# A change to a kernel

A Trainium2 kernel in raw Bass. Each change is traced through the code before it is run; then its result is given, and at the end why.

## The inputs

From the reference program:

~~~python
D_MODEL = 1024
BATCH = 1
SEQ = 256
DEPTH = 1
SSD_HEADS = 16
SSD_HEAD_DIM = 64
SSD_INNER = SSD_HEADS * SSD_HEAD_DIM
SSD_GROUPS = 2
SSD_STATE = 128
SSD_CONV = 4
SSD_CHUNK = 128
CONV_CH = SSD_INNER + 2 * SSD_GROUPS * SSD_STATE
SB_HEADS = 8
SB_HEAD_DIM = 64
SB_INNER = SB_HEADS * SB_HEAD_DIM
SB_BLOCK = 128
N_BRANCH = 2
MEM_LEN = 256
XA_HEADS = 4
XA_HEAD_DIM = 128
XA_INNER = XA_HEADS * XA_HEAD_DIM
N_EXPERTS = 32
TOP_K = 4
D_FF = D_MODEL
SWIGLU_LIMIT = 7.0
SWIGLU_ALPHA = 1.702
MOE_BLOCK = 256
EPS = 1e-6
SPLIT_Z = SSD_INNER
SPLIT_XBC = SPLIT_Z + CONV_CH
SPLIT_DT = SPLIT_XBC + SSD_HEADS
SPLIT_Q = SPLIT_DT + SB_INNER
SPLIT_K = SPLIT_Q + SB_INNER
SPLIT_V = SPLIT_K + SB_INNER
N_IN = SPLIT_V + N_BRANCH * D_MODEL
kernel_name = "hybrid_ssd_stickbreak_moe_block"
~~~

The reference program's inputs, by name, type and shape:

~~~text
x: float32 [1, 256, 1024]
mem: float32 [1, 256, 1024]
g_mix: float32 [1, 1024]
w_in: float32 [1, 1024, 6160]
conv_w: float32 [1, 4, 1536]
conv_b: float32 [1, 1536]
dt_bias: float32 [1, 16]
a_log: float32 [1, 16]
d_skip: float32 [1, 16]
g_ssd: float32 [1, 1024]
w_ssd_out: float32 [1, 1024, 1024]
w_sb_out: float32 [1, 512, 1024]
w_out: float32 [1, 1024, 1024]
g_xattn: float32 [1, 1024]
g_mem: float32 [1, 1024]
w_xq: float32 [1, 1024, 512]
w_xkv: float32 [1, 1024, 1024]
w_xo: float32 [1, 512, 1024]
g_moe: float32 [1, 1024]
w_router: float32 [1, 1024, 32]
b_router: float32 [1, 32]
w_gu: float32 [1, 32, 1024, 2048]
b_gu: float32 [1, 32, 2048]
w_down: float32 [1, 32, 1024, 1024]
b_down: float32 [1, 32, 1024]
g_final: float32 [1024]
~~~

## The kernel

This version passes the check below. Parts that the changes do not touch are left out, as marked.

~~~python
from contextlib import ExitStack
import numpy as np
import concourse.bass as bass
from concourse import mybir
F32 = mybir.dt.float32
F32R = mybir.dt.float32r
BF16 = mybir.dt.bfloat16
U32 = mybir.dt.uint32
I32 = mybir.dt.int32
ALU = mybir.AluOpType
ACT = mybir.ActivationFunctionType
AX = mybir.AxisListType
P = 128
D = 1024
T = 256
TB = T // P
KD = D // P
# ... lines 18 to 20 left out
NCB = (D + 2 * GRP * NST) // P
# ... lines 22 to 26 left out
COL_Z, COL_XBC = 0, D
# ... lines 28 to 34 left out
SW = 512
# ... lines 36 to 46 left out
def stripes():
    s = [("xbc", "w_in", COL_XBC + SW * i, KD, "channel", "act") for i in range(3)]
    s += [("q", "w_in", COL_Q, KD, "channel", "act"), ("k", "w_in", COL_K, KD, "channel", "act"),
          ("v", "w_in", COL_V, KD, "token", "act")]
    s += [("z", "w_in", COL_Z + SW * i, KD, "token", "act") for i in range(2)]
    s += [("gate", "w_in", COL_G + SW * i, KD, "token", "act") for i in range(4)]
    for i in range(2):
        s += [("ssd_out", "w_ssd_out", SW * i, KD, "token", "dve"),
              ("sb_out", "w_sb_out", SW * i, SB_IN // P, "token", "dve")]
    s += [("xk", "w_xkv", 0, KD, "channel", "act")]
    s += [("out", "w_out", SW * i, KD, "token", "dve") for i in range(2)]
    s += [("xv", "w_xkv", H_XA * DX, KD, "token", "act")]
    s += [("xq", "w_xq", 0, KD, "channel", "act")]
    s += [("xo", "w_xo", SW * i, H_XA * DX // P, "token", "dve") for i in range(2)]
    return s
STRIPES = stripes()
FIRST = {}
for _n, _s in enumerate(STRIPES):
    FIRST.setdefault(_s[0], _n)
CHUNKS = [(n, c) for n, st in enumerate(STRIPES) for c in range(st[3] // 4)]
CHUNKS.remove((FIRST["xv"], 1))
CHUNKS.insert(CHUNKS.index((FIRST["xq"], 1)) + 1, (FIRST["xv"], 1))
CHUNK_AT = {c: i for i, c in enumerate(CHUNKS)}
FRONT_CH = len(CHUNKS)
EMPTIED = sorted(range(len(STRIPES)), key=lambda n: CHUNK_AT[(n, STRIPES[n][3] // 4 - 1)])
def emptied(n):
    if STRIPES[n][0] == "xbc":
        return "conv", 4 * (n + 1)
    before = EMPTIED[:EMPTIED.index(n) + 1]
    return STRIPES[n][5], sum(STRIPES[i][5] == STRIPES[n][5] and STRIPES[i][0] != "xbc" for i in before)
def products_done(n):
    return CHUNK_AT[(n, STRIPES[n][3] // 4 - 1)] + 1
SPLIT = 3
KT = 4
RING_SPLIT = RING - 2 * SPLIT - 1
LO_DVE = 2
LAST_RAW = FRONT_CH - RING_SPLIT
X_SLOT, HALF_SLOT = RING_SPLIT, RING_SPLIT + 1
def slot(m):
    return m % RING_SPLIT
def filled(m):
    return 16 * sum(slot(i) == slot(m) for i in range(m + 1))
LO_HALF = KT // 2
def lo_tile(m, k):
    if m == 0:
        return ("dve", k + 1) if k < LO_HALF else ("pool", k - LO_HALF + 1)
    if m < LO_DVE:
        return "dve", KT * m - LO_HALF + k + 1
    return "pool", LO_HALF + KT * (m - LO_DVE) + k + 1
def lo_counts(m):
    return dict(lo_tile(m, k) for k in range(KT))
def lo_count(m):
    return lo_tile(m, KT - 1)
def hi_count(m, k):
    return k + 1 if m == 0 else KT + m
def halves_pair(m):
    return (HALF_SLOT + 2 * (m % SPLIT)) // 2
QUADS = 5
RING_QUADS = RING // 4
KV_QUAD, SPARE_QUAD = RING_QUADS, RING_QUADS + 1
QUAD_ORDER = [KV_QUAD, 0, 1, 2, SPARE_QUAD]
STEP_PR = BODY * EXP_PR
assert (LAST_RAW % RING_SPLIT, RING_SPLIT, X_SLOT) == (2, 5, 5)
assert STEP_PR % OLD_PAIRS == 0
assert PAIRS == 2 * QUADS and halves_pair(FRONT_CH - 3) == 3 and halves_pair(FRONT_CH - 1) == 5
DN_PR = EXP_PR - GU_PR
MAIN_PR = NE * EXP_PR
def gu_at(n, c):
    return c if n == 0 else n * EXP_PR - DN_PR + c
def dn_at(n, c):
    return (n + 1) * EXP_PR - DN_PR + GU_PR + c if n < NE - 1 else MAIN_PR - DN_PR + c
ONCE = PAIRS
GATHERED_IN = {3: (0, 2, 4, 6), **{n: (2 * (n % GE),) for n in range(GE, NE - GE)}}
GATHERS_BY = {n: GE + sum(len(GATHERED_IN.get(i, ())) for i in range(n + 1)) for n in range(NE)}
TURNED_IN = 6
BIASED_IN = (29, 30)
FIN_IN = (28, 29)
EARLY = [(0, 3), (1, 0), (1, 1), (0, 2), (0, 0), (1, 2), (1, 3)]
HALVED = 5 * QUADS
SHIFTED = 2 * HALVED
LAST_WHOLE = MAIN_PR // 2 - 11
def home(m):
    return (m - (ONCE < m < SHIFTED)) % PAIRS
def whole(quad):
    return HALVED <= quad <= LAST_WHOLE
def pair_sem(m):
    return home(m) - home(m) % 2 if whole(m // 2) else home(m)
def pair_filled(m):
    if m == ONCE:
        return 16
    return 16 * sum(i != ONCE and pair_sem(i) == pair_sem(m) and not (whole(i // 2) and i % 2)
                    for i in range(m + 1 if not whole(m // 2) else m - m % 2 + 1))
def last_user(m):
# ... lines 140 to 147 stand in the diff
SQUARED = {"x": 1, "y": 5, "mem": 7, "h1": 8, "h2a": 9, "h2b": 10, "final0": 11, "final1": 12}
ROW_MIX, ROW_XATTN, ROW_MEM, ROW_SSD = 0, KD, 2 * KD, 3 * KD
ROW_CW = 4 * KD
ROW_CB = ROW_CW + CONV * NCB
ROW_FIN = ROW_CB + NCB
ROWS = ROW_FIN + KD
def build(nc, x, mem, g_mix, w_in, conv_w, conv_b, dt_bias, a_log, d_skip, g_ssd, w_ssd_out,
          w_sb_out, w_out, g_xattn, g_mem, w_xq, w_xkv, w_xo, g_moe, w_router, b_router,
          w_gu, b_gu, w_down, b_down, g_final, out):
    mats = {"w_in": w_in[0], "w_xkv": w_xkv[0], "w_ssd_out": w_ssd_out[0], "w_sb_out": w_sb_out[0],
            "w_out": w_out[0], "w_xq": w_xq[0], "w_xo": w_xo[0]}
    ctx = ExitStack()
    with ctx:
        def sb(name, shape, dt=F32):
            return ctx.enter_context(nc.sbuf_tensor(name, shape, dt))
        def sem(name):
            return ctx.enter_context(nc.semaphore(name))
        def aligned():
            return -(-nc.sbuf_base // 32) * 32
        aligned_of = {}
        ring_at = aligned()
        ring = sb("ring", [P, RING, CH])
        h_at = aligned()
        h = sb("h", [P, TB, D])
        nT_at = aligned()
        nT = sb("nT", [P, KD, T])
        once = nc.alloc_sbuf_tensor_at("once", [P, 2, CH], F32, offset=h_at)
        xT_hi = nc.alloc_sbuf_tensor_at("xT_hi", [P, KD, T], F32R, offset=ring_at + RING_SPLIT * CH * 4)
        xT_lo = nc.alloc_sbuf_tensor_at("xT_lo", [P, KD, T], F32R, offset=nT_at)
        w_parts = nc.alloc_sbuf_tensor_at("w_parts", [P, SPLIT, 2, CH], F32R, offset=ring_at + HALF_SLOT * CH * 4)
        w_hi, w_lo = w_parts[:, :, 0, :], w_parts[:, :, 1, :]
        xbuf = sb("xbuf", [P, 3072])
        spare_at = aligned()
        spare = sb("spare", [P, 2, CH])
        xcT_at = aligned()
        xcT = sb("xcT", [P, NCB, T])
        aligned_of["qT"] = aligned()
        qT = sb("qT", [P, H_SB // 2, T])
        spare_quad = nc.alloc_sbuf_tensor_at("spare_quad", [P, 4, CH], F32, offset=spare_at)
        aligned_of["xs"] = aligned()
        xs = sb("xs", [P, TB, D])
        kv_at = aligned()
        kv = sb("kv", [P, CH])
        small = sb("small", [P, CH])
        gates_at = aligned()
        gates = sb("gates", [P, TB, 2 * D])
        xn_at = aligned()
        xn = sb("xn", [P, TB, D])
        kv_quad = nc.alloc_sbuf_tensor_at("kv_quad", [P, 4, CH], F32, offset=kv_at)
        aligned_of["scr"] = aligned()
        scr = sb("scr", [P, 4, 512])
        aligned_of["junk"] = aligned()
        junk_t = sb("junk", [P, 2 * TB * TABW])
        pcol = sb("pcol", [P, ROWS])
        ident = sb("ident", [P, P])
        ones = sb("ones", [P, P])
        u_strict = sb("u_strict", [P, P])
        front_tri = sb("front_tri", [P, 4, P])
        nones, u_incl, l_strict, nl_incl = (front_tri[:, i, :] for i in range(4))
        identx = sb("identx", [P, TABW])
        iota_s = sb("iota_s", [P, SLOTS])
        iota_e = sb("iota_e", [P, NE])
        wr = sb("wr", [P, KD, NE])
        gmoe = sb("gmoe", [P, KD])
        head_rows = sb("head_rows", [P, 3, H_SSD])
        brt = sb("brt", [P, NE])
        ss = sb("ss", [P, 16])
        mhalf = sb("mhalf", [P, 4])
        lg = sb("lg", [P, TB, NE])
        top8 = sb("top8", [P, TB, 8])
        idx8 = sb("idx8", [P, TB, 8], U32)
        idxf = sb("idxf", [P, TB, TOPK])
        g4 = sb("g4", [P, TB, TOPK])
        rsm = sb("rsm", [P, 8])
        xas = sb("xas", [P, 3, 2 * H_XA])
        mask = sb("mask", [P, TB, NE], BF16)
        ones_b = sb("ones_b", [P, P], BF16)
        strict_b = sb("strict_b", [P, P], BF16)
        gate_d = sb("gate_d", [P, TB, NE])
        gateT = sb("gateT", [2 * NE, TB, P])
# ... lines 228 to 240 left out
        kT = kv[:, 0:D].rearrange("p (c t) -> p c t", t=T)
        v = kv[:, D:].rearrange("p (b d) -> p b d", b=TB)
        scr2 = small[:, 0:1024].rearrange("p (a b) -> p a b", a=2)
# ... lines 244 to 248 left out
        z = xbuf[:, 0:TB * D].rearrange("p (b d) -> p b d", b=TB)
        xw = xbuf[:, TB * D:TB * D + D]
        merged = z
# ... lines 252 to 259 left out
        gfac = scr2
# ... lines 261 to 266 left out
        prob = xbuf[:, 0:TB * D].rearrange("p (u m) -> p u m", m=T)
# ... lines 268 to 271 left out
        hn_hi = nc.alloc_sbuf_tensor_at("hn_hi", [P, TB, D], F32R, offset=h_at)
        hn_lo = nc.alloc_sbuf_tensor_at("hn_lo", [P, TB, D], F32R, offset=xn_at)
        bdn = xs[:, 0, 0:SW]
# ... lines 275 to 311 left out
        ps = ctx.enter_context(nc.psum_tensor("ps", [P, 8, 512], F32))
# ... lines 313 to 324 left out
        normed, normed_act, sq_dve = sem("normed"), sem("normed_act"), sem("sq_dve")
# ... lines 326 to 331 left out
        stripe_out = {"act": sem("stripe_out_act"), "dve": sem("stripe_out_dve"), "conv": conv_done}
# ... lines 333 to 343 left out
        sb_lg, sb_log, sb_sp, sb_acc, sb_min, sb_w, sb_wm, sb_o, sb_out = map(
            sem, ("sb_lg", "sb_log", "sb_sp", "sb_acc", "sb_min", "sb_w", "sb_wm", "sb_o", "sb_out"))
# ... lines 346 to 365 left out
        def low_part(eng, ops, name, m, tiles=range(KT)):
            eng.wait_ge(slot_full[slot(m)], filled(m))
            for k in tiles:
                eng.wait_ge(hi_ready, hi_count(m, k))
                c = slice(k * SW, (k + 1) * SW)
# ... lines 371 to 376 left out
        def _(sp_):
# ... lines 378 to 396 left out
            def first_free(q):
# ... lines 398 to 409 left out
                elif r == KV_QUAD:
                    sp_.wait_ge(stripe_out["dve"], emptied(FIRST["sb_out"] + 2)[1])
# ... lines 412 to 421 left out
            for m, (n, c) in enumerate(CHUNKS):
# ... lines 423 to 426 left out
                src = mats[mat][c * 4 * P:(c + 1) * 4 * P, col:col + SW]
# ... lines 428 to 446 left out
                if m == CHUNK_AT[(FIRST["xk"], 1)]:
                    sp_.wait_ge(sb_o, 4)
                    for i in range(4):
                        sp_.dma_start(bgu[quadrant(i), :], b_gu[0, :, i * SW:(i + 1) * SW]).then_inc(moe_in, 16)
                if m == CHUNK_AT[(FIRST["xv"], 0)]:
                    sp_.wait_ge(chunk_used, products_done(FIRST["sb_out"] + 2))
# ... lines 453 to 469 left out
            for n in range(2, NE + 1):
# ... lines 471 to 479 left out
                if n == NE - 3:
                    sp_.wait_ge(chunk_used, FRONT_CH + gu_at(NE - GE - 1, GU_PR))
                    for half in range(2):
                        sp_.dma_start(bdn[quadrant(half), :], b_down[0, :, half * SW:(half + 1) * SW]
# ... lines 484 to 514 left out
        def _(pool):
            def root(name, c0, cols, width, dve_sums=0):
# ... lines 517 to 520 left out
                nc.gpsimd.tensor_scalar(s, s, 1.0 / width, EPS, ALU.mult, ALU.add).then_inc(mean_sq, 1)
# ... lines 522 to 540 left out
            root("x", 0, 2, D, 1)
# ... lines 542 to 545 left out
            nc.gpsimd.tensor_tensor(wr[:], wr[:], gmoe[:].unsqueeze(2).broadcast_to([P, KD, NE]),
                                    ALU.mult).then_inc(wr_ready, 1)
# ... lines 548 to 561 left out
            root("y", 4, 4, D // GRP)
            low_part(pool, nc.gpsimd, "pool", 23)
            root("mem", 2, 2, D)
            for m in range(24, 38):
                low_part(pool, nc.gpsimd, "pool", m)
            root("h1", 8, 2, D, 2)
            for m in range(38, FRONT_CH):
                low_part(pool, nc.gpsimd, "pool", m)
            root("h2a", 10, 1, D)
            root("h2b", 11, 1, D)
            pool.wait_ge(hn_hi_ready, 1)
            nc.gpsimd.tensor_tensor(hn_lo[:], hn2[:], hn_hi[:], ALU.subtract).then_inc(hn_lo_ready, 1)
            root("final0", 12, 1, D)
            root("final1", 13, 1, D)
        N_CONST = 5 + 4 + 2 + 4 * 2
        @block.tensor
        def _(pe):
            mm = nc.tensor.matmul
            xT, memT2, sbT2, oT2 = (xT_hi, xT_lo), (mem_hi, mem_lo), (sb_hi, sb_lo), (o_hi, o_lo)
            def stripe(n, src, parts=(0, 1), tr=None, tiles=None, blocks=range(TB)):
                _, _, _, kt, layout, _ = STRIPES[n]
                b0 = 2 * (n % 2)
                if n >= 2 and parts[0] == 0 and blocks[0] == 0:
                    eng, count = emptied(n - 2)
                    pe.wait_ge(stripe_out[eng], count)
# ... lines 587 to 595 left out
            def low_tile(m, k):
                eng, count = lo_tile(m, k)
                pe.wait_ge(lo_ready[eng], count)
            def pairs(m, src):
                hi, lo = (w[:, m % SPLIT, :].rearrange("p (k n) -> p k n", k=4) for w in (w_hi, w_lo))
                return [(hi, src[0]), (lo, src[0]), (hi, src[1])]
            def channel_products(n, src, c, b0, tiles):
                passes = pairs(CHUNK_AT[(n, c)], src)
                if n == 0:
                    first_products(c, b0, passes)
                    return
                for cb in range(4):
                    if n == FIRST["xq"] and c == 1 and cb == 2:
                        i.then_inc(xq_half, 1)
                    for k in range(4):
                        if cb == 0:
                            if tiles is not None:
                                pe.wait_ge(tiles, 4 * c + k + 1)
                            low_tile(CHUNK_AT[(n, c)], k)
                        for q, (w, a) in enumerate(passes):
                            i = mm(ps[:, b0 + cb // 2, (cb % 2) * T:(cb % 2 + 1) * T],
                                   w[:, k, cb * P:(cb + 1) * P], a[:, 4 * c + k, :],
                                   start=(c == 0 and k == 0 and q == 0 and cb % 2 == 0),
                                   stop=(c == 1 and k == 3 and q == len(passes) - 1), skip_group_check=True)
                i.then_inc(chunk_used, 1)
            def first_products(c, b0, passes):
                m = CHUNK_AT[(0, c)]
                for q in (0, 2, 1):
                    w, a = passes[q]
                    for k in range(4):
                        t = 4 * c + k
                        if q == 0:
                            pe.wait_ge(hi_ready, hi_count(m, k))
                            pe.wait_ge(x_hi_dve if t < 2 else x_hi, t + 1 if t < 2 else t - 1)
                        elif q == 2:
                            pe.wait_ge(x_lo, t + 1)
                        else:
                            low_tile(m, k)
                        for cb in range(4):
                            i = mm(ps[:, b0 + cb // 2, (cb % 2) * T:(cb % 2 + 1) * T],
                                   w[:, k, cb * P:(cb + 1) * P], a[:, t, :],
                                   start=(t == 0 and q == 0 and cb % 2 == 0), stop=(t == KD - 1 and q == 1),
                                   skip_group_check=True)
                i.then_inc(chunk_used, 1)
            def head_products(n, b, passes):
                for q, (w, a) in enumerate(passes):
                    if b == 0 and q == 2:
                        pe.wait_ge(xa_olo, 2)
                    for k in range(4):
                        if b == 0 and q == 0:
                            pe.wait_ge(xa_oout, k // 2 + 1)
                        if b == 0 and q == 1:
                            low_tile(CHUNK_AT[(n, 0)], k)
                        elif b == 0 and q == 0:
                            pe.wait_ge(hi_ready, hi_count(CHUNK_AT[(n, 0)], k))
                        i = mm(ps[:, 2 * (n % 2) + b, :], a[:, k, b * P:(b + 1) * P], w[:, k, :],
                               start=(k == 0 and q == 0), stop=(k == 3 and q == 2))
                return i
            def token_products(n, src, c, b0, tiles, blocks=range(TB), middle=None):
                passes = pairs(CHUNK_AT[(n, c)], src)
                for b in blocks:
                    if n == FIRST["xo"]:
                        i = head_products(n, b, passes)
                        continue
                    for k in range(4):
                        if middle is not None and k == 3:
                            middle()
                        if b == 0:
                            if tiles is not None:
                                pe.wait_ge(tiles, 4 * c + k + 1)
                            low_tile(CHUNK_AT[(n, c)], k)
                        for q, (w, a) in enumerate(passes):
                            i = mm(ps[:, b0 + b, :], a[:, 4 * c + k, b * P:(b + 1) * P], w[:, k, :],
                                   start=(c == 0 and k == 0 and q == 0),
                                   stop=(4 * c + k == STRIPES[n][3] - 1 and q == len(passes) - 1))
                if b == TB - 1:
                    i.then_inc(chunk_used, 1)
                elif n == FIRST["xo"] + 1:
                    i.then_inc(xo_half, 1)
            def transposes(n, src):
# ... lines 676 to 682 stand in the diff
                        i.then_inc(tr_done, 1)
            def pair_transposes(src, quarters):
                for j in quarters:
                    for k in (2 * j, 2 * j + 1):
                        for b in range(TB):
                            i = nc.tensor.transpose(ps[:, K_BANK[j], k % 2 * T + b * P:k % 2 * T + (b + 1) * P],
                                                    src[:, b, k * P:(k + 1) * P], ident[:])
                    i.then_inc(tr_done, 1)
            def ones_products(times, bank=2):
                for _ in range(times):
                    mm(ps[:, bank, 0:P], ones[:], ones[:], start=True, stop=True)
            pe.wait_ge(consts, 2)
            ones_products(WARM[0])
            pe.wait_ge(prm_in, 16 * 7)
            pe.wait_ge(consts, 5)
            nc.tensor.transpose(ps[:, 3, 0:ROWS], prow, ident[0:ROWS, 0:ROWS]).then_inc(pt_done, 1)
            ones_products(WARM[1])
            pe.wait_ge(normed_act, 1)
            pe.wait_ge(normed, NORMED[TR_X])
            pair_transposes(xn, (0, 1, 2, 3))
            for n in range(3):
                stripe(n, xT, tiles=x_lo if n == 0 else None)
            pe.wait_ge(consts, 9)
            pe.wait_ge(dt_hi, 1)
            pe.wait_ge(dt_lo, 1)
            for k in range(KD):
                for q, (w, a) in enumerate(((w_dt_hi, xT_hi), (w_dt_lo, xT_hi), (w_dt_hi, xT_lo))):
                    i = mm(ps[0:H_SSD, 4, 0:T], w[:, k, :], a[:, k, :], start=(k == 0 and q == 0),
                           stop=(k == KD - 1 and q == 2))
            i.then_inc(dt_chan, 1)
            stripe(FIRST["q"], xT, parts=(0,))
            pe.wait_ge(dt_taken, 1)
            for b in range(TB):
                i = nc.tensor.transpose(ps[:, 4, b * H_SSD:(b + 1) * H_SSD], dtT[:, b * P:(b + 1) * P],
                                        ident[0:H_SSD, 0:H_SSD])
            i.then_inc(dt_proj, 1)
            stripe(FIRST["q"], xT, parts=(1,))
            stripe(FIRST["k"], xT)
            pe.wait_ge(da_ready, 1)
            da = dt4[:, 5, :, :].rearrange("p b h -> p (b h)")
            mm(ps[:, 4, 32:64], u_incl, da, start=True, stop=True)
            mm(ps[:, 4, 64:96], l_strict, da, start=True, stop=True).then_inc(cs_done, 1)
            pe.wait_ge(silu_done, 3)
            for b in range(TB):
                for g in range(GRP):
                    i = mm(ps[:, 5, (b * GRP + g) * P:(b * GRP + g + 1) * P], xcT[:, 8 + g, b * P:(b + 1) * P],
                           xcT[:, 10 + g, b * P:(b + 1) * P], start=True, stop=True)
            i.then_inc(cb_done, 1)
            def xs_transposes(half):
                if half:
                    pe.wait_ge(xs_out, 2)
                for b in range(TB):
                    for k in range(4):
                        i = nc.tensor.transpose(ps[:, 6 + b, k * P:(k + 1) * P],
                                                xcT[:, 4 * half + k, b * P:(b + 1) * P], ident[:])
                i.then_inc(xs_tr, 1)
            xs_transposes(0)
            stripe(FIRST["v"], xT, parts=(0,))
            xs_transposes(1)
            pe.wait_ge(cs_exp, 1)
            for g in range(GRP):
                i = nc.tensor.transpose(ps[:, 4, g * P:(g + 1) * P], xcT[:, 8 + g, 0:P], ident[:])
            i.then_inc(xs_tr, 1)
            stripe(FIRST["v"], xT, parts=(1,))
            def seg(j):
                pe.wait_ge(d_ready, j + 1)
                if j >= 2:
                    pe.wait_ge(e_ready, j - 1)
                else:
                    pe.wait_ge(xs_out, 4)
                mm(ps[:, 6 + j % 2, :], l_strict, dfac[:, j % 2, :], start=True, stop=True).then_inc(seg_done, 1)
            def y_diag(j):
                pe.wait_ge(g_ready, j + 1)
                b, q = j // 4, j % 4
                if j == 0:
                    pe.wait_ge(xdt_ready, 1)
                    pe.wait_ge(xs_out, 5)
                if b == 1 and q % 2 == 0:
                    pe.wait_ge(y_taken, q // 2 + 1)
                for i4 in range(4):
# ... lines 763 to 791 left out
            def sb_logits(i):
# ... lines 793 to 797 left out
                else:
                    pe.wait_ge(sb_out, i - 1)
# ... lines 800 to 850 left out
            pe.wait_ge(normed, NORMED[TR_Y])
# ... lines 852 to 854 left out
            pe.wait_ge(sb_out, 4)
# ... lines 856 to 858 left out
            pe.wait_ge(normed, NORMED[TR_MEM])
            pair_transposes(memx, (0, 1, 2, 3))
            stripe(FIRST["sb_out"], sbT2)
            stripe(FIRST["ssd_out"] + 2, xT)
            stripe(FIRST["sb_out"] + 2, sbT2)
            stripe(FIRST["xk"], memT2, parts=(0,), tiles=m_lo)
            pe.wait_ge(m_lo, KD)
            transposes(TR_MERGED, merged)
# ... lines 867 to 869 left out
            pe.wait_ge(stripe_out["dve"], emptied(FIRST["out"])[1])
# ... lines 871 to 873 left out
            pe.wait_ge(stripe_out["dve"], emptied(FIRST["out"] + 1)[1])
            pair_transposes(h, (2, 3))
            stripe(FIRST["xq"], xT, tiles=h_lo)
            for hd in range(H_XA):
                if hd == 0:
                    pe.wait_ge(xq_out, 1)
                elif hd == 2:
                    pe.wait_ge(stripe_out["act"], emptied(FIRST["xq"])[1])
# ... lines 882 to 893 left out
            for hd in range(H_XA):
                if hd == 0:
                    pe.wait_ge(stripe_out["act"], emptied(FIRST["xv"])[1])
# ... lines 897 to 904 left out
            pe.wait_ge(stripe_out[emptied(n - 1)[0]], emptied(n - 1)[1])
# ... lines 906 to 915 left out
            pe.wait_ge(stripe_out["dve"], emptied(n)[1])
# ... lines 917 to 939 left out
            ones_products(WARM[2], 4)
# ... lines 941 to 1165 left out
        def _(act):
            af = nc.scalar.activation
            count = [0]
            def step(ins):
                count[0] += 1
                ins.then_inc(act_step, 1)
                act.wait_ge(act_step, count[0])
# ... lines 1173 to 1189 left out
            def empty(n, func=ACT.Copy, scale=1.0, ahead=True):
# ... lines 1191 to 1200 left out
                else:
                    dst = {"v": lambda: v[:, :, :], "xv": lambda: xv,
                           "z": lambda: z[:, :, i * SW:(i + 1) * SW],
                           "gate": lambda: gates[:, :, i * SW:(i + 1) * SW]}[name]()
                return af(dst, src, func, scale=scale).then_inc(stripe_out["act"], 1)
# ... lines 1206 to 1211 left out
            def first_high(tiles):
                act.wait_ge(slot_full[slot(0)], filled(0))
                for k in tiles:
                    c = slice(k * SW, (k + 1) * SW)
# ... lines 1216 to 1309 left out
            act.wait_ge(stripe_out["act"], emptied(FIRST["z"] + 1)[1])
# ... lines 1311 to 1330 left out
            act.wait_ge(stripe_out["act"], emptied(FIRST["gate"] + 3)[1])
            for half in range(2):
                af(gates[:, half, :], gates[:, half, :], ACT.Sigmoid).then_inc(gate_sig, 1)
            splits_to(28)
            high_tiles(TR_MEM, mem_hi, pcol[:, ROW_MEM:ROW_MEM + KD], (0, 1, 2, 3), m_hi)
# ... lines 1336 to 1347 left out
            act.wait_ge(stripe_out["dve"], emptied(FIRST["out"] + 1)[1])
# ... lines 1349 to 1357 left out
            af(xqT[:, 2:4, :], ps[:, 2 * (n % 2) + 1, :].rearrange("p (c t) -> p c t", t=T), ACT.Copy,
               scale=DX ** -0.5).then_inc(stripe_out["act"], 1)
# ... lines 1360 to 1381 left out
            act.wait_ge(stripe_out["dve"], emptied(FIRST["xo"])[1])
# ... lines 1383 to 1404 left out
            def take_gain(i):
                act.wait_ge(fin_done, i + 1)
                half = slice(i % 2 * SW, (i % 2 + 1) * SW)
# ... lines 1408 to 1445 left out
        def _(dve):
            V = nc.vector
            count = [0]
            def step(ins):
                count[0] += 1
                ins.then_inc(dve_step, 1)
                dve.wait_ge(dve_step, count[0])
            def squares(dst, src, c0):
                V.tensor_tensor_reduce(out=dst[:, 1, :], in0=src[:, 1, :], in1=src[:, 1, :], scale=1.0, scalar=0.0,
                                       op0=ALU.mult, op1=ALU.add,
                                       accum_out=ss[:, c0 + 1:c0 + 2]).then_inc(sq_dve, 1)
            def normalise(dst, src, c0, blocks=(1,)):
                for b in blocks:
                    V.tensor_scalar(dst[:, b], src[:, b], ss[:, c0 + b:c0 + b + 1], None,
                                    ALU.mult).then_inc(normed, 1)
# ... lines 1461 to 1468 left out
            def low_tiles(lo, hi, gain, quarters, high, ready, first=0):
                for j in quarters:
                    dve.wait_ge(high, 2 * (j - first) + 2)
                    for k in (2 * j, 2 * j + 1):
                        V.scalar_tensor_tensor(out=lo[:, k, :], in0=ps[:, K_BANK[j], k % 2 * T:(k % 2 + 1) * T],
                                               scalar=gain[:, k:k + 1], in1=hi[:, k, :], op0=ALU.mult,
                                               op1=ALU.subtract).then_inc(ready, 1)
            dve.wait_ge(tr_done, 1)
            for k in range(2):
                V.tensor_scalar(xT_hi[:, k, :], ps[:, K_BANK[0], k * T:(k + 1) * T], g_mix_k[:, k:k + 1], None,
                                ALU.mult).then_inc(x_hi_dve, 1)
# ... lines 1480 to 1485 left out
            def convolve(c):
                n, cb = c // 4, c % 4
                raw = ps[:, 2 * (n % 2) + cb // 2, (cb % 2) * T:(cb % 2 + 1) * T]
                for tap in range(3):
# ... lines 1490 to 1492 left out
                    i = V.scalar_tensor_tensor(out=xcT[:, c, back:], in0=raw[:, 0:T - back],
                                               scalar=pcol[:, ROW_CW + tap * NCB + c:ROW_CW + tap * NCB + c + 1],
                                               in1=xcT[:, c, back:], op0=ALU.mult, op1=ALU.add)
                    if tap < 2:
                        step(i)
# ... lines 1498 to 1507 left out
            V.tensor_tensor(dt4[:, 0], ps[:, 4, 0:32].rearrange("p (b h) -> p b h", b=TB), per_head(0),
                            ALU.add).then_inc(dt_raw, 1)
            dve.wait_ge(dt_raw, 1)
            V.scalar_tensor_tensor(out=dt4[:, 1], in0=dt4[:, 0], scalar=-1.0, in1=dt4[:, 0],
                                   op0=ALU.mult, op1=ALU.max).then_inc(dt_raw, 1)
            dve.wait_ge(dt_log, 1)
            step(V.scalar_tensor_tensor(out=dt4[:, 4], in0=dt4[:, 0], scalar=0.0, in1=dt4[:, 3],
                                        op0=ALU.max, op1=ALU.add))
            dve.wait_ge(a_ready, 1)
            V.scalar_tensor_tensor(out=dt4[:, 5], in0=dt4[:, 4], scalar=-1.0, in1=per_head(1),
                                   op0=ALU.mult, op1=ALU.mult).then_inc(da_ready, 1)
            dve.wait_ge(da_ready, 1)
            def d_factor(j):
# ... lines 1521 to 1523 left out
                V.tensor_tensor(dfac[:, j % 2, :].rearrange("p (h l) -> p h l", h=4),
                                u_incl.unsqueeze(1).broadcast_to([P, 4, P]),
                                dt4[:, 5, b, 4 * q:4 * q + 4].unsqueeze(2).broadcast_to([P, 4, P]),
                                ALU.mult).then_inc(d_ready, 1)
            def g_factor(j):
# ... lines 1529 to 1532 left out
                V.tensor_tensor(gfac[:, j % 2, :].rearrange("p (h l) -> p h l", h=4),
                                efac[:, j % 2, :].rearrange("p (h l) -> p h l", h=4),
                                cbm[:, b * GRP + q // 2, :].unsqueeze(1).broadcast_to([P, 4, P]),
                                ALU.mult).then_inc(g_ready, 1)
# ... lines 1537 to 1540 left out
            V.tensor_tensor(cbm[:], ps[:, 5, :].rearrange("p (c l) -> p c l", c=4),
                            u_incl.unsqueeze(1).broadcast_to([P, 4, P]), ALU.mult).then_inc(cbm_ready, 1)
# ... lines 1543 to 1546 left out
            for b in range(TB):
                i = V.tensor_tensor(xdt[:, b, :].rearrange("p (h d) -> p h d", d=PD),
                                    xs[:, b, :].rearrange("p (h d) -> p h d", d=PD), heads(dt4[:, 4, b, :]), ALU.mult)
                if b == 0:
                    step(i)
                else:
                    i.then_inc(xdt_ready, 1)
            for b in range(TB):
                xb = xs[:, b, :].rearrange("p (h d) -> p h d", d=PD)
                step(V.tensor_tensor(xb, xb, heads(head_rows[:, 2, :]), ALU.mult))
            def take_y(b, half):
                dve.wait_ge(ydiag, 4 * b + 2 * half + 2)
                yy = xs[:, b, half * 512:(half + 1) * 512]
                V.tensor_tensor(yy, ps[:, 4 + half, :], yy, ALU.add).then_inc(y_taken, 1)
# ... lines 1561 to 1565 left out
            V.tensor_tensor(xw.rearrange("p (h d) -> p h d", d=PD), xdt[:, 0, :].rearrange("p (h d) -> p h d", d=PD),
                            heads(dt4[:, 7, 0, :]), ALU.mult).then_inc(xw_ready, 1)
# ... lines 1568 to 1570 left out
            d_factor(4)
            d_factor(5)
            take_y(0, 1)
            g_factor(4)
            g_factor(5)
            d_factor(6)
            d_factor(7)
            take_y(1, 0)
            g_factor(6)
            g_factor(7)
            take_y(1, 1)
            dve.wait_ge(yoff_done, 1)
            dve.wait_ge(ydiag, 8)
            yo = gfac[:].rearrange("p a b -> p (a b)").rearrange("p (h d) -> p h d", d=PD)
            V.tensor_tensor(yo, ps[:, 6:8, :].rearrange("p a (h d) -> p (a h) d", d=PD), heads(dt4[:, 6, 1, :]),
                            ALU.mult).then_inc(yoff_taken, 1)
            dve.wait_ge(yoff_taken, 1)
            dve.wait_ge(y_taken, 4)
            step(V.tensor_tensor(xs[:, 1, :], xs[:, 1, :], gfac[:].rearrange("p a b -> p (a b)"), ALU.add))
            def diag(t):
                return [t[:, e, :].rearrange("p (c t) -> p c t", t=P)[:, 0:3:2, :] for e in range(2)]
            keep = u_strict[:].unsqueeze(1).broadcast_to([P, 2, P])
            def sb_softplus(i):
                dve.wait_ge(sb_log, i + 1)
                step(V.scalar_tensor_tensor(out=sp[i % 2], in0=ps[:, 4 + 2 * (i % 2):6 + 2 * (i % 2), 0:SBC],
                                            scalar=0.0, in1=sp[i % 2], op0=ALU.max, op1=ALU.add))
                a, b = diag(sp[i % 2])
                step(V.tensor_tensor(a, a, keep, ALU.mult))
                V.tensor_tensor(b, b, keep, ALU.mult).then_inc(sb_sp, 1)
            def sb_clip(i):
                dve.wait_ge(sb_acc, i + 1)
                if i >= 2:
                    dve.wait_ge(sb_o, i - 1)
                V.tensor_scalar(wsb[i % 2], ps[:, 4 + 2 * (i % 2):6 + 2 * (i % 2), 0:SBC], 0.0, None,
                                ALU.min).then_inc(sb_min, 1)
            def sb_mask(i):
                dve.wait_ge(sb_w, i + 1)
                a, b = diag(wsb[i % 2])
                step(V.tensor_tensor(a, a, keep, ALU.mult))
                V.tensor_tensor(b, b, keep, ALU.mult).then_inc(sb_wm, 1)
            def sb_take(i):
                dve.wait_ge(sb_o, i + 1)
                step(V.tensor_copy(sb_hi[:, i, :], ps[:, 4 + 2 * (i % 2), 0:T]))
                V.tensor_tensor(sb_lo[:, i, :], ps[:, 4 + 2 * (i % 2), 0:T], sb_hi[:, i, :],
                                ALU.subtract).then_inc(sb_out, 1)
            dve.wait_ge(cb_done, 1)
            dve.wait_ge(yoff_done, 1)
            sb_softplus(0)
            sb_softplus(1)
            dve.wait_ge(silu_z, 1)
            V.tensor_tensor(xs[:], xs[:], z, ALU.mult).then_inc(y_full, 1)
            sb_clip(0)
            sb_clip(1)
            sb_mask(0)
            sb_mask(1)
            sb_take(0)
            sb_take(1)
            dve.wait_ge(rstd, 2)
            for b in range(TB):
                step(V.tensor_scalar(xs[:, b, 0:512], xs[:, b, 0:512], ss[:, 4 + 2 * b:5 + 2 * b], None, ALU.mult))
                V.tensor_scalar(xs[:, b, 512:], xs[:, b, 512:], ss[:, 5 + 2 * b:6 + 2 * b], None,
                                ALU.mult).then_inc(normed, 1)
            sb_softplus(2)
            sb_softplus(3)
            sb_clip(2)
            sb_clip(3)
            sb_mask(2)
            sb_mask(3)
            sb_take(2)
            sb_take(3)
            g_ssd_k = pcol[:, ROW_SSD:ROW_SSD + KD]
            low_tiles(xT_lo, xT_hi, g_ssd_k, (0, 1), y_hi, y_lo)
            dve.wait_ge(rstd, 3)
            normalise(memx, memx, 2, blocks=(0, 1))
            low_tiles(xT_lo, xT_hi, g_ssd_k, (2, 3), y_hi, y_lo)
            dve.wait_ge(gate_sig, 2)
            for n in range(2):
                c = slice(n * SW, (n + 1) * SW)
                s = FIRST["ssd_out"] + 2 * n
                dve.wait_ge(chunk_used, products_done(s))
# ... lines 1651 to 1663 stand in the diff
                for b in range(TB):
                    dve.wait_ge(xhi_ready, 2 * half + b + 1)
                    k, t = slice(4 * half, 4 * half + 4), slice(b * P, (b + 1) * P)
                    V.tensor_tensor(xT_lo[:, k, t], ps[:, 4 + 2 * b + half, :].rearrange("p (k t) -> p k t", k=4),
                                    xT_hi[:, k, t], ALU.subtract).then_inc(xlo_ready, 1)
            def add_stripe(name, n):
                s = FIRST[name] + n
                hc = h[:, :, n * SW:(n + 1) * SW]
                dve.wait_ge(chunk_used, products_done(s))
                V.tensor_tensor(hc, ps[:, 2 * (s % 2):2 * (s % 2) + 2, :], hc,
                                ALU.add).then_inc(stripe_out["dve"], 1)
            g_xattn_k = pcol[:, ROW_XATTN:ROW_XATTN + KD]
            add_stripe("out", 0)
            low_tiles(xT_lo, xT_hi, g_xattn_k, (0, 1), h_hi, h_lo)
            add_stripe("out", 1)
            dve.wait_ge(stripe_out["dve"], emptied(FIRST["out"] + 1)[1])
            squares(z, h, 8)
            low_tiles(xT_lo, xT_hi, g_xattn_k, (2, 3), h_hi, h_lo)
            dve.wait_ge(rstd, 4)
            for hd in range(H_XA):
                dve.wait_ge(xa_lg, hd + 1)
                u = slice(2 * hd, 2 * hd + 2)
                step(V.tensor_reduce(xas[:, 0, u], ps[:, 4 + hd, :].rearrange("p (b m) -> p b m", b=TB),
                                     AX.X, ALU.max, negate=True))
                V.tensor_tensor(xas[:, 0, u], xas[:, 0, u], ss[:, 8:8 + TB], ALU.mult).then_inc(xa_max, 1)
            for hd in range(H_XA):
                dve.wait_ge(xa_exp, 2 * hd + 2)
                u = slice(2 * hd, 2 * hd + 2)
                step(V.reciprocal(xas[:, 2, u], xas[:, 1, u]))
                V.tensor_tensor(prob[:, u, :], prob[:, u, :], xas[:, 2, u].unsqueeze(2).broadcast_to([P, TB, T]),
                                ALU.mult).then_inc(xa_prob, 1)
            for hd in range(2):
                dve.wait_ge(xa_tr, hd + 1)
                V.tensor_copy(probT[:, hd].rearrange("p m t -> p (m t)"), ps[:, 4 + hd, :]).then_inc(xa_trout_dve, 1)
            for i in range(2):
                dve.wait_ge(xa_oout, i + 1)
                V.tensor_tensor(o_lo[:, 2 * i:2 * i + 2, :].rearrange("p h t -> p (h t)"), ps[:, 4 + i, :],
                                o_hi[:, 2 * i:2 * i + 2, :].rearrange("p h t -> p (h t)"),
                                ALU.subtract).then_inc(xa_olo, 1)
            add_stripe("xo", 0)
            n = FIRST["xo"] + 1
            def add_block(b):
                hc = h[:, b, SW:2 * SW]
                V.tensor_tensor(hc, ps[:, 2 * (n % 2) + b, :], hc, ALU.add).then_inc(h2_added, 1)
            def h2_copy(half, b, bank, nth):
                dve.wait_ge(tr_done, 4 * TR_H2 + nth)
                V.tensor_copy(nT[:, 4 * half:4 * half + 4, b * P:(b + 1) * P],
                              ps[:, bank, :].rearrange("p (k t) -> p k t", k=4)).then_inc(h2_dve, 1)
            def next_sel(col):
                V.tensor_copy(sel, identx[:, bass.ds(col, GE)].unsqueeze(2)
                              .broadcast_to([P, GE, SLOTS])).then_inc(sel_ready, 1)
            dve.wait_ge(xo_half, 1)
            add_block(0)
            h2_copy(0, 1, 5, 2)
            h2_copy(1, 0, H2_BANKS[0], 3)
            dve.wait_ge(chunk_used, products_done(n))
            add_block(1)
            dve.wait_ge(consts, N_CONST)
            next_sel(0)
            dve.wait_ge(late_in, 48)
            for b in range(TB):
                dve.wait_ge(rstd, 5 + b)
                dve.wait_ge(rt_done, b + 1)
                step(V.scalar_tensor_tensor(out=lg[:, b, :], in0=ps[:, 6 + b, 0:NE],
                                            scalar=ss[:, 10 + b:11 + b], in1=brt[:], op0=ALU.mult, op1=ALU.add))
                step(V.max(out=top8[:, b, :], in_=lg[:, b, :]))
                step(V.max_index(out=idx8[:, b, :], in_max=top8[:, b, :], in_values=lg[:, b, :]))
                step(V.tensor_copy(idxf[:, b], idx8[:, b, 0:TOPK]))
                step(V.tensor_tensor(oh4[:, b], iota_e[:].unsqueeze(1).broadcast_to([P, TOPK, NE]),
                                     idxf[:, b].unsqueeze(2).broadcast_to([P, TOPK, NE]), ALU.is_equal))
                with nc.allow_low_precision(reason="sums of zeros and ones"):
                    V.tensor_reduce(mask[:, b], oh4[:, b].rearrange("p j e -> p e j"), AX.X,
                                    ALU.add).then_inc(rt_mask, 1)
            V.tensor_scalar(rsm[:, 0:TB], top8[:, :, 0], -1.0, None, ALU.mult).then_inc(rt_max, 1)
            dve.wait_ge(rt_mask, 2)
            dve.wait_ge(rk_done, 1)
            r0 = rankx[:, :, 0:NE]
            step(V.scalar_tensor_tensor(out=r0, in0=ps[:, 7, 0:TB * NE].rearrange("p (b e) -> p b e", b=TB),
                                        scalar=1.0, in1=mask[:], op0=ALU.add, op1=ALU.mult))
            iota_b = iota_s[:].unsqueeze(1).broadcast_to([P, GE, SLOTS])
# ... lines 1744 to 1750 left out
            def take_gathered(buf, k0, bank=7):
                g = gmoe[:, k0:k0 + 2].unsqueeze(2).broadcast_to([P, 2, T])
                V.tensor_tensor(buf[:, k0:k0 + 2, :], ps[:, bank, :].rearrange("p (k s) -> p k s", k=2), g,
                                ALU.mult).then_inc(gather_out, 1)
# ... lines 1755 to 1761 left out
            step(V.reciprocal(rsm[:, 4:4 + TB], rsm[:, 2:2 + TB]))
            step(V.tensor_tensor(g4[:], g4[:], rsm[:, 4:4 + TB].unsqueeze(2).broadcast_to([P, TB, TOPK]), ALU.mult))
            step(V.tensor_tensor(ohg, oh4, g4[:].unsqueeze(3).broadcast_to([P, TB, TOPK, NE]), ALU.mult))
            V.tensor_reduce(gate_d[:], ohg.rearrange("p b j e -> p b e j"), AX.X, ALU.add).then_inc(rt_mask, 1)
            dve.wait_ge(rt_mask, 3)
            step(V.memset(rankx[:, :, NPASS * NE:], -1.0))
            step(V.memset(gatex[:, :, NPASS * NE:], 0.0))
            for p_ in range(NPASS):
                c = slice(p_ * NE, (p_ + 1) * NE)
                if p_:
                    step(V.tensor_scalar(rankx[:, :, c], r0, -float(SLOTS * p_), None, ALU.add))
                step(V.tensor_copy(gatex[:, :, c], gate_d[:]))
# ... lines 1774 to 1776 left out
            def selections(gr, n, hot=onehot_r):
                dve.wait_ge(hot_ready, gr + 1)
                for b in range(TB):
                    i = V.tensor_tensor(gatehot[:, b],
                                        hot[:, b].unsqueeze(2).broadcast_to([P, GE, 2, SLOTS]),
                                        gatex[:, b, bass.ds(gr * GE, GE)].unsqueeze(2).unsqueeze(2)
                                        .broadcast_to([P, GE, 2, SLOTS]), ALU.mult)
# ... lines 1784 to 1787 left out
            def activations(n, used):
# ... lines 1789 to 1793 left out
                V.scalar_tensor_tensor(out=ul, in0=ul, scalar=1.0, in1=gl, op0=ALU.add,
                                       op1=ALU.mult).then_inc(up_ready, 1)
                dve.wait_ge(up_ready, n + 1)
                dve.wait_ge(sg_ready, n + 1)
                V.tensor_tensor(actv.rearrange("s (k q) -> s k q", k=8), ul.rearrange("s (q k) -> s k q", k=8),
                                sg.rearrange("s (q k) -> s k q", k=8), ALU.mult).then_inc(act_ready, 1)
# ... lines 1800 to 1851 left out
            for b in range(TB):
                dve.wait_ge(rstd, 7 + b)
                V.scalar_tensor_tensor(out=xn[:, b, :], in0=whole[b], scalar=ss[:, 12 + b:13 + b], in1=gfin,
                                       op0=ALU.mult, op1=ALU.mult).then_inc(out_ready, 1)
# ... lines 1856 to 1858 left out
def kernel(**inputs):
# ... lines 1860 to 1867 left out
    args.append(nc.dram_tensor("out_h", (1, T, D), F32, kind="ExternalOutput").ap())
# ... lines 1869 to 1871 left out
~~~

## The check

Each version is built for the chip and then run in the instruction-level simulator with its race detector on. The run must end, and the outputs must be finite and agree with the reference within bounds. A version can fail by a data race, a semaphore race, a deadlock, NaN or inf, wrong values, a read of memory that it has not written, or a refusal by the build. The simulator fills memory that was never written with NaN and refuses most reads of bytes that still belong to an earlier tile.

## Change 1, to the kernel above

~~~diff
--- before.py
+++ after.py
@@ -140,8 +140,8 @@
     return max(i for i in range(m - m % 2 if whole(m // 2) else m)
                if i != ONCE and (home(i) == home(m) or whole(m // 2) and home(i) // 2 == home(m) // 2))
 TR_X, TR_Y, TR_MEM, TR_MERGED, TR_H1, TR_H2 = range(6)
-NORMED = [1, 3, 5, 7]
-WARM = (18, 8, 10)
+NORMED = [1, 3, 5]
+WARM = (18, 8, 4)
 XLO = {TR_MERGED: (2, 4)}
 K_BANK = (5, 7, 4, 6)
 H2_BANKS = (4, 5)
@@ -676,7 +676,7 @@
                 for half in range(2):
                     for b in range(TB):
                         if half == 0:
-                            pe.wait_ge(normed, NORMED[n])
+                            pe.wait_ge(stripe_out["dve"], emptied(FIRST["out"] - 1)[1])
                         for k in range(4):
                             i = nc.tensor.transpose(ps[:, 4 + 2 * b + half, k * P:(k + 1) * P],
                                                     src[:, b, (4 * half + k) * P:(4 * half + k + 1) * P], ident[:])
@@ -1651,13 +1651,11 @@
                 V.tensor_tensor(merged[:, :, c], ps[:, 2 * (s % 2):2 * (s % 2) + 2, :], gates[:, :, c],
                                 ALU.mult).then_inc(stripe_out["dve"], 1)
                 s += 1
+                stick = ps[:, 2 * (s % 2):2 * (s % 2) + 2, :]
                 dve.wait_ge(chunk_used, products_done(s))
-                V.tensor_tensor(scr2[:], ps[:, 2 * (s % 2):2 * (s % 2) + 2, :],
-                                gates[:, :, D + n * SW:D + (n + 1) * SW], ALU.mult).then_inc(stripe_out["dve"], 1)
-                dve.wait_ge(stripe_out["dve"], 2 * n + 2)
-                i = V.tensor_tensor(merged[:, :, c], merged[:, :, c], scr2[:], ALU.add)
-                i.then_inc(normed, 1)
-                dve.wait_ge(normed, NORMED[TR_MEM] + n + 1)
+                step(V.tensor_tensor(stick, stick, gates[:, :, D + n * SW:D + (n + 1) * SW], ALU.mult))
+                dve.wait_ge(stripe_out["dve"], 2 * n + 1)
+                V.tensor_tensor(merged[:, :, c], stick, merged[:, :, c], ALU.add).then_inc(stripe_out["dve"], 1)
                 if n == 0:
                     low_tiles(mem_lo, mem_hi, pcol[:, ROW_MEM:ROW_MEM + KD], (0, 1, 2, 3), m_hi, m_lo)
             for half in range(2):
~~~

### Trace

1. Hunks in order.
 - `NORMED` loses its fourth entry, 7.
 - `WARM` goes from (18, 8, 10) to (18, 8, 4), which reaches `ones_products(WARM[2], 4)` on bank 4.
 - In `transposes(n, src)` the PE wait moves from `normed` to `stripe_out["dve"]`, with the count `emptied(FIRST["out"] - 1)[1]`. The transposes write banks 4 to 7.
 - In the DVE merge loop the stick product is written back into its own PSUM banks (`stick`) instead of `scr2`, and goes through `step` on `dve_step`. The add into `merged` now increments `stripe_out["dve"]`. The `normed` increments and the wait on them are gone.

2. `NORMED` shortened: which printed reads index it? `NORMED[TR_X]`, `NORMED[TR_Y]` and `NORMED[TR_MEM]` use 0, 1 and 2, all still present. Index 3 was read by `transposes(TR_MERGED, merged)`, and that line is replaced. The values 1, 3 and 5 come before the merge loop's former increments, so they do not shift. Whether an unprinted line waits for `normed` at 6 or 7 cannot be seen.

3. `WARM[2]` at 4 runs `mm(ps[:, bank, 0:P], ones[:], ones[:], start=True, stop=True)` four times instead of ten. Nothing printed increments or counts on those products, so only timing alters.

4. The stick product: are the operands legal? `V.tensor_tensor(stick, stick, gates[...], ALU.mult)` has one PSUM input and one SBUF input, and an F32 output in PSUM. The Trainium skill (PSUM) allows a VectorE instruction at most one tensor input from PSUM, and wants 4-byte dtypes for its writes. Both hold. The add, `V.tensor_tensor(merged[:, :, c], stick, merged[:, :, c], ALU.add)`, likewise has one PSUM input. Shapes are [P, 2, 512] throughout. The multiplication is exactly in place at F32, element for element.

5. Is the in-place write ordered? For n = 0, s = 12 and then `s += 1` gives 13, so `stick` is banks 2 and 3. The DVE waits for `chunk_used` at `products_done(13)`, so the PE has finished that stripe. `step` waits for the product before the add reads it. The add also reads `merged[:, :, c]`, written by the previous multiplication, whose increment is number 1; `dve.wait_ge(stripe_out["dve"], 2 * n + 1)` waits for 1. For n = 1 that wait is for 3, the third increment. Both RAW pairs on the DVE have waits.

6. Can the PE reuse banks 2 and 3 too soon? Stripe 15 starts with `eng, count = emptied(n - 2)`, that is `emptied(13)`. Before that can be judged, the indices need writing out from `stripes()`: xbc 0 to 2, q 3, k 4, v 5, z 6 and 7, gate 8 to 11. The loop over `i in range(2)` then gives ssd_out 12, sb_out 13, ssd_out 14, sb_out 15. Then xk is 16, out 17 and 18, xv 19, xq 20, xo 21 and 22. `emptied(13)` counts the "dve" stripes 12 and 13, giving 2. The second increment now sits on the add, the last reader of `stick`, so stripe 15 cannot overwrite it early. Stripe 17 waits for `emptied(15)`, count 4, the n = 1 add.

7. Increments of `stripe_out["dve"]` by the merge loop: n = 0 gives 1 (multiplication) and 2 (add), n = 1 gives 3 and 4. The total is 4, as the old code gave with its scr2 product. So `emptied(FIRST["sb_out"] + 2)[1]` in the `KV_QUAD` wait, count 4, still matches, and it now also covers the add.

8. The new wait in `transposes`: what does `emptied(FIRST["out"] - 1)[1]` come to? `FIRST["out"]` is 17, so the argument is 16. Stripe 16 is `("xk", "w_xkv", 0, KD, "channel", "act")`, not a sb_out stripe. `emptied` does not fall into the xbc branch. It returns `STRIPES[n][5]`, which is "act", with the number of "act" stripes that are not xbc up to that place in `EMPTIED`. The code keeps only `[1]` and pairs it with the "dve" semaphore.

9. That number: `EMPTIED` is sorted by the place of each stripe's last chunk. The one moved chunk, `(FIRST["xv"], 1)`, goes later than xq's, so nothing before stripe 16 changes place. The non-xbc "act" stripes up to and including 16 are q, k, v (3), z (2), gate (4) and xk (1), ten in all. The line is therefore `pe.wait_ge(stripe_out["dve"], 10)`. The last sb_out stripe is 15, whose "dve" count is 4.

10. Can `stripe_out["dve"]` reach 10 while the PE waits there? After the merge loop it stands at 4. The next printed increments are in `add_stripe("out", 0)`, which first does `dve.wait_ge(chunk_used, products_done(s))` with s = 17. The PE issues stripe 17's products only after `transposes(TR_MERGED, merged)`, since they need the transposed `merged`, and the PE issues its block in order. So the semaphore stays at 4 while the PE waits for 10.

11. Could some other increment supply the difference? `emptied` assigns the "dve" semaphore one count per "dve" stripe: 12, 13, 14, 15, 17, 18, 21, 22, eight at the most over the whole kernel. Of these, the last xo stripe's adds go to `h2_added` rather than to this semaphore. The ACT's `empty` increments `stripe_out["act"]`, a different semaphore. Even ignoring order, 10 exceeds what the printed increments give. An unprinted extra increment before this place would also break the exact count of 5 that the PE relies on in `pe.wait_ge(stripe_out["dve"], emptied(FIRST["out"])[1])`.

12. Is the wait really on the executed path? It stands under `if half == 0` inside the loop over `b`, so it is met at half 0, b 0, before the first transpose, with no other condition printed. The call `transposes(TR_MERGED, merged)` is printed in the PE block after `pe.wait_ge(m_lo, KD)`. That wait is met: the n = 0 pass runs `low_tiles(mem_lo, ...)` with eight increments, and `mem_hi` comes from the ACT. So the PE does arrive there.

13. Meanwhile the DVE, after `low_tiles` and the n = 1 pass, enters `for half in range(2)` and stops on `dve.wait_ge(xhi_ready, ...)`, which depends on the transposes. Engines wait on each other from there on.

14. Weighing. The in-place PSUM product and the shifted counts close on the lines of steps 4 to 7. The wait in `transposes` asks for 10 where 4 is the value reached, on every schedule and independent of timing. No printed line gives an earlier race or a bad value. The forecast is a hang with the PE at the TR_MERGED transposes.

Verdict before the run: it deadlocks (chance of passing: 3 in 100).

### Result

The version deadlocked.

~~~text
DeadlockException: Deadlock detected!
simulate(): machine quiescent with 57 timeline(s) still parked — deadlock:
  core 0 I-1219: parked on SemWait { wait: SyncWait { sync_type: semaphore, id: 136, ant_name: Some("hi_ready"), wait_mode: sem_ge_imm, wait_value: Some(37), wait_reg: None }, receive_overhead_ns: 35 }
  core 0 I-171: parked on SemWait { wait: SyncWait { sync_type: semaphore, id: 140, ant_name: Some("lo_ready_pool"), wait_mode: sem_ge_imm, wait_value: Some(130), wait_reg: None }, receive_overhead_ns: 0 }
  core 0 I-2794: parked on SemWait { wait: SyncWait { sync_type: semaphore, id: 161, ant_name: Some("stripe_out_dve"), wait_mode: sem_ge_imm, wait_value: Some(10), wait_reg: None }, receive_overhead_ns: 29 }
[cut]
~~~

## Trying a fix

Steps 8 to 10 found this: I-2794 is parked on `stripe_out_dve` for 10, the "act" count of stripe 16. A repair must name stripe 15, `FIRST["sb_out"] + 2`, whose "dve" count 4 is the final merged add, as the `KV_QUAD` wait does. The message is cut.

~~~diff
--- before.py
+++ after.py
@@ -677,5 +677,5 @@
                     for b in range(TB):
                         if half == 0:
-                            pe.wait_ge(stripe_out["dve"], emptied(FIRST["out"] - 1)[1])
+                            pe.wait_ge(stripe_out["dve"], emptied(FIRST["sb_out"] + 2)[1])
                         for k in range(4):
                             i = nc.tensor.transpose(ps[:, 4 + 2 * b + half, k * P:(k + 1) * P],
~~~

The wait becomes 4, reached by the n = 1 add, before any transpose and without help from stripe 17. Both halves of `merged` are then written, since the DVE adds complete in order. Increment 5 needs stripe 17, behind this wait, so it cannot be counted early. The remaining risk is a left-out line that still counts `normed` to 7, or one that relied on the removed wait; neither is likely. Chance of passing: 90 in 100.

The patched version passed the check.

The run confirms that a wait for 4 ends the hang and that no second fault that the check finds lay behind it; the patched version was not run on a chip. The patch cures the fault and gives up no part of the change. "A repair must name stripe 15" is too strong: any expression giving the "dve" count 4 would serve. "Increment 5 needs stripe 17, behind this wait" rests on a left-out line for that stripe's call. The count does not need it: increment 5 stands after increment 4 in the DVE's block, so it cannot stand in for a merged add.

## Why change 1 failed

The deciding rule is from the code: a count belongs to the semaphore that `emptied` names with it. Before the change the line waited for `normed` at 7: five increments up to the memory rows, then one from each add into `merged`, so semaphore and count matched. A chip would hang too: the Trainium skill's page on debugging hangs lists unsatisfiable semaphore waits as a cause (not run on one).

The trace in hindsight. The forecast of a deadlock was right, and steps 8 to 10 decided it.

Step 2 left open whether an unprinted line waits for `normed` at 6 or 7. The patched version passes with the same shortened list, so no such line blocks it. The same pass clears, for the simulator and together with the rest, the in-place PSUM product of steps 4 to 7 and the four warm-up products of step 3. Steps 10 and 13 lean on left-out lines for stripe 17's call and for the increments of `xhi_ready`.

To carry over. When the count of a wait comes from a helper that returns a semaphore and a count together, evaluate the helper at the index used and check that the semaphore it returns is the one waited on.
